# A change to a kernel

A Trainium2 kernel in raw Bass. Each change is traced through the code before it is run; then its result is given, and at the end why.

## The inputs

From the reference program:

~~~python
D_MODEL = 1024
BATCH = 1
SEQ = 1024
DEPTH = 1
MEM_LEN = 256
HEAD_DIM = 64
SB_HEADS = 8
FOX_HEADS = 8
MEM_HEADS = 4
SB_WIDTH = SB_HEADS * HEAD_DIM
FOX_WIDTH = FOX_HEADS * HEAD_DIM
MEM_WIDTH = MEM_HEADS * HEAD_DIM
MIX_WIDTH = SB_WIDTH + FOX_WIDTH + MEM_WIDTH
TOTAL_HEADS = SB_HEADS + FOX_HEADS + MEM_HEADS
IN_WIDTH = 3 * SB_WIDTH + 3 * FOX_WIDTH + FOX_HEADS + MEM_WIDTH + MIX_WIDTH
Q_BLOCK = 128
EPS = 1e-6
kernel_name = "hybrid_stickbreak_fox_memxattn"
_drawn_inputs = setup_inputs
def setup_inputs(seed: int = 0) -> dict:
    key = jax.random.key(seed)
    ks = jax.random.split(key, 11)
    f32 = jnp.float32
    x = jax.random.normal(ks[0], (BATCH, SEQ, D_MODEL), f32)
    mem = jax.random.normal(ks[1], (BATCH, MEM_LEN, D_MODEL), f32)
    norm_w = 1.0 + 0.02 * jax.random.normal(ks[2], (DEPTH, D_MODEL), f32)
    w_in = jax.random.normal(ks[3], (DEPTH, D_MODEL, IN_WIDTH), f32) * D_MODEL ** -0.5
    b_forget = 0.1 * jax.random.normal(ks[4], (DEPTH, FOX_HEADS), f32)
    mem_norm_w = 1.0 + 0.02 * jax.random.normal(ks[5], (DEPTH, D_MODEL), f32)
    w_mem_kv = jax.random.normal(ks[6], (DEPTH, D_MODEL, 2 * MEM_WIDTH), f32) * D_MODEL ** -0.5
    out_norm_w = 1.0 + 0.02 * jax.random.normal(ks[7], (DEPTH, MIX_WIDTH), f32)
    w_out = jax.random.normal(ks[8], (DEPTH, MIX_WIDTH, D_MODEL), f32) * MIX_WIDTH ** -0.5
    final_norm_w = 1.0 + 0.02 * jax.random.normal(ks[9], (D_MODEL,), f32)
    return {"x": x, "mem": mem, "norm_w": norm_w, "w_in": w_in, "b_forget": b_forget,
            "mem_norm_w": mem_norm_w, "w_mem_kv": w_mem_kv, "out_norm_w": out_norm_w,
            "w_out": w_out, "final_norm_w": final_norm_w}
def setup_inputs(seed=0):
    import zlib
    import numpy as np
    out = dict(_drawn_inputs(seed))
    spreads = {}
    factors = {'norm_w': 3.402,
     'b_forget': 3.965,
     'mem_norm_w': 7.793,
     'out_norm_w': 5.732,
     'final_norm_w': 2.849}
    for name, (base, spread) in spreads.items():
        noise = np.random.default_rng([zlib.crc32(name.encode()), seed]).standard_normal(out[name].shape)
        drawn = base * np.exp(spread * noise) if base else spread * noise
        out[name] = __import__('jax').numpy.asarray(drawn.astype(out[name].dtype))
    for name, factor in factors.items():
        out[name] = (out[name] * factor).astype(out[name].dtype)
    return out
~~~

## The kernel

This version passes the check below. Parts that the changes do not touch are left out, as marked.

~~~python
from contextlib import ExitStack
import concourse.bass as bass
from concourse import mybir
ALU = mybir.AluOpType
ACT = mybir.ActivationFunctionType
AX_X = mybir.AxisListType.X
F32 = mybir.dt.float32
F32R = mybir.dt.float32r
I32 = mybir.dt.int32
P = 128
D = 1024
S = 1024
KT = D // P
NB = S // P
HD = 64
NPAIR = 4
MPAIR = 2
MEM = 256
MB = MEM // P
NT_OUT = 2 * NPAIR + MPAIR
FH = 8
CW = 512
EPS = 1e-6
SCALE = HD ** -0.5
LOWEST = -3.0e38
UNITS = 2 * NB
# ... lines 27 to 32 stand in the diff
N_TILES = MEM_TILE0 + 2 * MPAIR + 2 * MPAIR
FIRST_PIECES = 2 * FIRST_TILES
TURN_PIECES = 20
# ... lines 36 to 40 left out
SB_PIECES = [p for j, w in enumerate(["Q", "K", "V", "G0", "G1"]) for p in tile_pieces(w, j)]
FX_PIECES = [p for j, w in enumerate(["Q", "K", "V"]) for p in tile_pieces(w, j)]
LAST_PIECES = ([("memT", None, g, 1) for g in range(4)]
               + [("memK", 0, 0, 4), ("memK", 1, 1, 4), ("memV", 2, 0, 4), ("memV", 3, 1, 4)]
               + tile_pieces("memQ0", 4) + tile_pieces("memQ1", 5) + tile_pieces("memG0", 6))
PIECES = {"sb": SB_PIECES, "fx": FX_PIECES, "last": LAST_PIECES, "mm": tile_pieces("memG1", 7)}
# ... lines 47 to 53 stand in the diff
    pieces, tail = PIECES[kind], TAIL[kind]
    n_steps = STEPS[kind]
    inside = pieces[:len(pieces) - tail]
    total = sum(p[3] for p in inside)
    ends, at = [], 0
    for p in inside:
        at += p[3]
        ends.append(at)
    first, behind = ACTIVE[kind]
    issued = [min(total, max(0, (s + 1 - first) * total // (behind - first))) for s in range(n_steps)]
    parts = [issued[s] - (issued[s - 1] if s else 0) for s in range(n_steps)]
    done = [[q for q, e in enumerate(ends) if (issued[s - 1] if s else 0) < e <= issued[s]] for s in range(n_steps)]
    return parts, done, list(range(len(inside), len(pieces)))
def head_block(u):
    return u // NB, NB - 1 - u % NB
class Causal:
    @staticmethod
    def width(u):
        return (head_block(u)[1] + 1) * P
# ... lines 73 to 76 left out
    def before(u):
        return sum(Causal.count(v) for v in range(u))
class Memory:
    @staticmethod
    def width(u):
        return MEM
# ... lines 83 to 86 left out
    def before(u):
        return u
def spans(width):
    return [(c, min(c + CW, width)) for c in range(0, width, CW)]
def hybrid_layer(nc, x, mem, w_tiles, w_forget, w_out, norm_w, mem_norm_w, out_norm_w, b_forget,
# ... lines 92 to 94 left out
    with ExitStack() as ctx:
        def sb(name, shape, dt=F32):
            return ctx.enter_context(nc.sbuf_tensor(name, shape, dt))
        def sem(name):
            return ctx.enter_context(nc.semaphore(name))
# ... lines 100 to 105 left out
        work = sb("work", [P, 6, S])
        negL = sb("negL", [P, 2, S])
        y = sb("y", [P, NB, 2, HD])
        silu = sb("silu", [P, 2, S])
        diag = sb("diag", [P, 2, P])
# ... lines 111 to 116 left out
        peak = sb("peak", [P, 4 * RING])
        npeak = sb("npeak", [P, 2 * UNITS])
# ... lines 119 to 122 left out
        banks = ctx.enter_context(nc.psum_tensor("banks", [P, 8, CW], F32))
        S_BANK, T_BANK, O_BANK, PJ_BANK = 0, 3, 5, 6
# ... lines 125 to 157 left out
        f_abs, f_exp, f_ln, f_scan, negL_out, negL_in = (sem("f_abs"), sem("f_exp"), sem("f_ln"), sem("f_scan"),
                                                         sem("negL_out"), sem("negL_in"))
        w_hi, w_lo = sem("w_hi"), sem("w_lo")
        piece_ready, piece_hi, piece_done, k_dup = sem("piece_ready"), sem("piece_hi"), sem("piece_done"), sem("k_dup")
        s_ready, sb_read, fx_read = sem("s_ready"), sem("sb_read"), sem("fx_read")
        fail_masked, beta_masked, scanned, sb_p = sem("fail_masked"), sem("beta_masked"), sem("scanned"), sem("sb_p")
        diag_ready, fx_max, fx_p = sem("diag_ready"), sem("fx_max"), sem("fx_p")
        t_ready, t_hi, t_lo, pv_done = sem("t_ready"), sem("t_hi"), sem("t_lo"), sem("pv_done")
# ... lines 166 to 175 left out
        dve_step = sem("dve_step")
# ... lines 177 to 182 left out
        SB_N, LAST_N = 12, 16
        def piece_no(kind, it, q):
            if kind == "sb":
                return it * TURN_PIECES + (FIRST_PIECES + q)
            if kind in ("fx", "last"):
                return it * TURN_PIECES + (FIRST_PIECES + SB_N + q)
            return FIRST_PIECES + (NPAIR - 1) * TURN_PIECES + SB_N + LAST_N + q
# ... lines 190 to 198 left out
        def chunk_no(kind, it, g):
            return it * 48 + g if kind == "sb" else it * 48 + (24 + g) if kind != "mm" else 48 * NPAIR + g
        group_no = chunk_no
# ... lines 202 to 227 left out
        def wait_alone(eng, what, value):
            value = value if isinstance(value, int) else eng.to_reg(value)
            eng.wait_ge(consts_in, 64)
            eng.wait_ge(what, value)
# ... lines 232 to 245 left out
            def phase(kind, it):
                pieces = PIECES[kind]
                if kind == "sb":
                    for h in range(2):
                        sp.dma_start(negL[:, h, :], negL_dram[bass.ds(it * 2 + h, 1), :].broadcast_to((P, S))
                                     ).then_inc(negL_in, 16)
                tiles = 0
                for q, piece in enumerate(pieces):
                    if piece[0] == "memT" and piece[2] == 0:
                        for b in range(MB):
                            sp.dma_start(mem_rows[b], mem[0, b * P:(b + 1) * P, :]).then_inc(mem_in, 16)
                    if closes_tile(piece):
                        n = tile_no(kind, it, piece[1])
                        if kind in ("sb", "fx") or n + 3 < N_TILES:
                            load_tile(n + 3)
                        if piece[0] == "K":
                            copy_keys(target_of(kind), piece_no(kind, it, q))
                        tiles += 1
                        if tiles == 1 and kind in ("fx", "last"):
                            wait(y_out, (it * 2 + 1) * 16)
                if kind == "last":
                    for m, h in ((0, 0), (0, 1), (1, 2), (1, 3)):
                        mine, other = (slice(0, HD), slice(HD, P)) if h % 2 == 0 else (slice(HD, P), slice(0, HD))
                        wait(piece_done, piece_no(kind, it, 4 + m) + 1)
                        sp.dma_start(mem_k[other, h, :, :].bitcast(F32), mem_k[mine, h, :, :].bitcast(F32)).then_inc(k_dup, 16)
                wait(piece_done, piece_no(kind, it, len(pieces) + 1) + 1)
                sp.dma_start(yT_dram[bass.ds(out_tile(kind, it, 0), 1), :, :], silu[:, side_of(kind, 0), :]).then_inc(y_out, 16)
                if kind in ("fx", "last"):
                    wait(y_out, (it * 2 + 2) * 16)
# ... lines 275 to 334 left out
        def _(pe):
# ... lines 336 to 360 left out
            def parts_of(kind, it):
                pieces = PIECES[kind]
# ... lines 363 to 403 left out
            def scores(kind, it, u):
                h, tb = head_block(u)
                geo = geometry(kind)
                q0 = slice(tb * P, (tb + 1) * P)
                if kind == "mm":
                    q = mem_q[:, h, q0]
                    k = mem_k[:, h, :, :]
                else:
                    q = q_of(region_of(kind))[:, h, q0]
                    k = k_of(region_of(kind))[:, h, :, :]
                for i, (c0, c1) in enumerate(spans(geo.width(u))):
                    g = geo.before(u) + i
                    if g >= 3:
                        if kind == "sb":
                            pe.wait_ge(sb_read, it * 24 + (g - 2))
                        elif kind == "mm":
                            pe.wait_ge(fx_p, unit_no(kind, it, g) - 2)
                        else:
                            pe.wait_ge(fx_read, it * 24 + (g - 2))
                    o = banks[:, S_BANK + g % 3, 0:c1 - c0]
                    pe.matmul(o, q, k[:, 0, c0:c1], start=True, stop=False)
                    pe.matmul(o, q, k[:, 1, c0:c1], start=False, stop=True).then_inc(s_ready, 1)
            def transposes(kind, it, u):
                h, tb = head_block(u)
                geo = geometry(kind)
                n_sb = geo.width(u) // P
                if kind == "sb":
                    pe.wait_ge(sb_p, unit_no(kind, it, u) + 1)
                    p = work[:, RING + u % RING, :]
                else:
                    pe.wait_ge(fx_p, unit_no(kind, it, u) + 1)
                    p = work[:, u % RING, :]
                for i in range((n_sb + 3) // 4):
                    g = geo.before(u) + i
                    if g >= 2:
                        pe.wait_ge(t_lo, group_no(kind, it, g) - 1)
                    for s in range(4 * i, min(4 * i + 4, n_sb)):
                        mm = pe.transpose(banks[:, T_BANK + g % 2, (s - 4 * i) * P:(s - 4 * i + 1) * P],
                                          p[:, s * P:(s + 1) * P], ident[:, :])
                    mm.then_inc(t_ready, 1)
            def values(kind, it, u):
                h, tb = head_block(u)
                geo = geometry(kind)
# ... lines 447 to 452 stand in the diff
                for i in range((n_sb + 3) // 4):
                    g = geo.before(u) + i
                    pe.wait_ge(t_lo, group_no(kind, it, g) + 1)
                    for s in range(4 * i, min(4 * i + 4, n_sb)):
                        part = pT[:, g % 3, :, (s - 4 * i) * P:(s - 4 * i + 1) * P]
                        pe.matmul(banks[:, O_BANK, o:o + P], part[:, 0, :], v[:, s, :], start=(s == 0), stop=(s == n_sb - 1))
# ... lines 459 to 478 stand in the diff
                        next(work_left)
                    if T_LAG <= i < N_UNITS[kind] + T_LAG:
# ... lines 481 to 486 stand in the diff
                    project_out(0, range(2 * NPAIR))
                pe.wait_ge(y_ready, pair_no(kind, it) + 1)
                for c in range(2 * pairs_of(kind)):
                    q = len(pieces) + c
                    pe.wait_ge(piece_done, piece_no(kind, it, q) - 1)
                    for b in range(4):
                        mm = pe.transpose(banks[:, bank_of(kind, it, q), b * P:(b + 1) * P],
                                          y_of[c // 2][:, 4 * (c % 2) + b, :, :].rearrange("p h c -> p (h c)"), ident[:, :])
                    mm.then_inc(piece_ready, 1)
            def project_out(m, tiles):
# ... lines 497 to 501 left out
                elif m == 0:
# ... lines 503 to 514 left out
            for c in range(2):
                pe.wait_ge(x_scaled, 4 * (c + 1))
                for k in range(KT):
# ... lines 518 to 520 left out
                    for b in range(4):
                        mm = pe.transpose(banks[:, T_BANK + g % 2, b * P:(b + 1) * P], work[:, b, k * P:(k + 1) * P], ident[:, :])
# ... lines 523 to 525 left out
            for c in range(2):
                tok = slice(c * CW, (c + 1) * CW)
                for k in range(KT):
                    f = slice(k * FH, (k + 1) * FH)
                    o = banks[0:FH, S_BANK + c, :]
# ... lines 531 to 534 left out
            for q in range(FIRST_PIECES):
                if q >= 2:
                    pe.wait_ge(piece_done, q - 1)
# ... lines 538 to 548 stand in the diff
                if m >= 2:
                    project_out(m, range(2 * NPAIR))
                project_out(m, range(2 * NPAIR, NT_OUT))
        @block.scalar
        def _(act):
# ... lines 554 to 556 left out
            def evacuate(kind, it, piece, q_no, bank):
                what, tile, c, _ = piece
                act.wait_ge(piece_ready, q_no + 1)
                src = banks[:, bank, :]
                cols = slice(c * CW, (c + 1) * CW)
                if what == "Q":
                    q = q_of(target_of(kind))
                    act.activation(q[0:HD, 0, cols], src[0:HD], ACT.Copy, scale=SCALE)
                    ins = act.activation(q[HD:P, 1, cols], src[HD:P], ACT.Copy, scale=SCALE)
                elif what == "K":
                    k = k_of(target_of(kind))
                    act.activation(k[0:HD, 0, 0, cols], src[0:HD], ACT.Copy)
                    ins = act.activation(k[HD:P, 1, 0, cols], src[HD:P], ACT.Copy)
                elif what == "V":
                    ins = act.activation(v_of(target_of(kind))[:, 4 * c:4 * c + 4, :, 0:HD],
                                         src.rearrange("p (b h c) -> p b h c", b=4, h=2), ACT.Copy)
                elif what in ("G0", "G1", "memG0", "memG1"):
                    if what in ("memG0", "memG1"):
                        act.wait_ge(y_out, 16 * (2 * NPAIR - 1 + int(what[-1])))
                    ins = act.activation(silu[:, int(what[-1]), cols], src, ACT.Sigmoid)
                elif what == "memT":
                    for i in range(2):
                        k = 2 * c + i
                        ins = act.activation(memT[:, 0, k, :], src[:, i * MEM:(i + 1) * MEM], ACT.Copy, scale=mem_g[:, k:k + 1])
                elif what == "memK":
                    act.activation(mem_k[0:HD, 2 * c, 0, :], src[0:HD, 0:MEM], ACT.Copy)
                    ins = act.activation(mem_k[HD:P, 2 * c + 1, 0, :], src[HD:P, 0:MEM], ACT.Copy)
                elif what == "memV":
                    for b in range(MB):
                        ins = act.activation(mem_v[:, b, 2 * c:2 * c + 2, 0:HD],
                                             src[:, b * P:(b + 1) * P].rearrange("p (h c) -> p h c", h=2), ACT.Copy)
                elif what in ("memQ0", "memQ1"):
                    h = 2 * int(what[-1])
                    act.activation(mem_q[0:HD, h, cols], src[0:HD], ACT.Copy, scale=SCALE)
                    ins = act.activation(mem_q[HD:P, h + 1, cols], src[HD:P], ACT.Copy, scale=SCALE)
                ins.then_inc(piece_hi, 1)
            def evacuate_and_split(kind, it, q):
                pieces = PIECES[kind]
# ... lines 595 to 599 left out
            def sigmoids(it, u):
                h, tb = head_block(u)
                if u >= RING:
                    act.wait_ge(t_ready, it * 48 + Causal.before(u - RING + 1))
                for i, (c0, c1) in enumerate(spans(Causal.width(u))):
                    g = Causal.before(u) + i
                    act.wait_ge(s_ready, chunk_no("sb", it, g) + 1)
                    src = banks[:, S_BANK + g % 3, 0:c1 - c0]
                    act.activation(work[:, u % RING, c0:c1], src, ACT.Sigmoid, scale=-1.0)
                    act.activation(work[:, RING + u % RING, c0:c1], src, ACT.Sigmoid).then_inc(sb_read, 1)
            def exponentials(kind, it, u):
                act.wait_ge(fx_max, unit_no(kind, it, u) + 1)
                h, tb = head_block(u)
                p = work[:, u % RING, 0:geometry(kind).width(u)]
                if kind == "mm":
                    if u >= RING:
                        act.wait_ge(t_ready, group_no(kind, it, u - RING) + 1)
                    act.activation(p, banks[:, S_BANK + u % 3, 0:MEM], ACT.Exp, bias=npeak[:, u:u + 1],
                                   accum_out=rowsum[:, h * NB + tb:h * NB + tb + 1]).then_inc(fx_p, 1)
                else:
                    act.activation(p, p, ACT.Exp, bias=npeak[:, u:u + 1], accum_out=rowsum[:, h * NB + tb:h * NB + tb + 1]).then_inc(fx_p, 1)
            def upper_parts(kind, it, u):
                geo = geometry(kind)
                n_sb = geo.width(u) // P
                for i in range((n_sb + 3) // 4):
                    g = geo.before(u) + i
                    n = min(4, n_sb - 4 * i) * P
                    act.wait_ge(t_ready, group_no(kind, it, g) + 1)
                    if g >= 3:
                        act.wait_ge(pv_done, group_no(kind, it, g) - 2)
                    act.activation(pT[:, g % 3, 0, 0:n], banks[:, T_BANK + g % 2, 0:n],
                                   ACT.Copy).then_inc(t_hi, 1)
            def output_lo(kind, it, half):
                geo = geometry(kind)
                act.wait_ge(pv_done, group_no(kind, it, geo.before(4 * half + 4)))
# ... lines 635 to 638 left out
            def mem_norm(stage):
                if stage == 0:
                    act.wait_ge(mem_in, 16 * MB)
                    for b in range(MB):
                        act.activation(work[:, RING + 2, :], mem_rows[b], ACT.Square, accum_out=rs[:, 2, b:b + 1]).then_inc(mem_ssq, 1)
                        act.wait_ge(mem_ssq, b + 1)
                else:
                    act.wait_ge(mem_rstd, 1)
                    for b in range(MB):
                        act.activation(mem_rows[b], mem_rows[b], ACT.Copy, scale=rs[:, 1, b:b + 1]).then_inc(mem_scaled, 1)
# ... lines 649 to 651 left out
            def y_hi(m):
                act.wait_ge(yb_in[m % 2], 16 * (m // 2 + 1))
                if m >= 2:
# ... lines 655 to 671 stand in the diff
                        y_hi(Y_STEP[i])
                    for q in done[i]:
                        evacuate_and_split(kind, it, q)
                    if T_LAG <= i < N_UNITS[kind] + T_LAG:
# ... lines 676 to 681 stand in the diff
            act.activation(w_parts[:, 0, 0, :], w_raw[:, :], ACT.Copy).then_inc(w_hi, 1)
            for b in range(NB):
                if b < 4:
# ... lines 685 to 687 left out
                act.activation(work[:, 4, :], work[:, b % 4, :], ACT.Square, accum_out=ssq[:, 0, b, 0:1]).then_inc(x_ssq, 1)
                act.wait_ge(x_ssq, b + 1)
                if b % 4 == 3:
                    act.wait_ge(x_rstd, b // 4 + 1)
                    for i in range(4):
                        act.activation(work[:, i, :], work[:, i, :], ACT.Copy, scale=rs[:, 1, b - 3 + i:b - 2 + i]).then_inc(x_scaled, 1)
                    act.wait_ge(consts_in, 64)
                    for k in range(KT):
                        g = (b // 4) * KT + k
                        act.wait_ge(xT_ready, g + 1)
                        act.activation(hT[:, 0, k, (b // 4) * CW:(b // 4 + 1) * CW], banks[:, T_BANK + g % 2, :], ACT.Copy,
                                       scale=in_g[:, k:k + 1]).then_inc(xT_hi, 1)
                if b == 3:
                    split_hi(1, 1)
                    act.wait_ge(wf_in, 16)
                    act.activation(forget_hi, diag[:, 0, 0:KT * FH], ACT.Copy).then_inc(wf_hi, 1)
            act.wait_ge(f_abs, 1)
            act.activation(work[0:FH, 2, :], work[0:FH, 1, :], ACT.Exp, scale=-1.0).then_inc(f_exp, 1)
            act.wait_ge(f_exp, 1)
            act.activation(work[0:FH, 3, :], work[0:FH, 2, :], ACT.Ln, bias=1.0).then_inc(f_ln, 1)
            for q in range(FIRST_PIECES):
# ... lines 709 to 719 stand in the diff
                cols = slice(c % 2 * CW, (c % 2 + 1) * CW)
                act.activation(mem_hl[:, 0, c // 2, cols], silu[:, c // 2, cols], ACT.Copy).then_inc(my_hi, 1)
            for m in range(NB):
# ... lines 723 to 727 left out
                act.activation(squares, res[m % RING], ACT.Square, accum_out=rs[:, 2, 0:1]).then_inc(res_ssq, 1)
        @block.gpsimd
        def _(pool):
            fill_one, fill_zero, fill_lowest = pool.to_reg(1.0), pool.to_reg(0.0), pool.to_reg(LOWEST)
# ... lines 732 to 735 left out
            def masks(it, u):
                h, tb = head_block(u)
                wait_alone(pool, sb_read, it * 24 + Causal.before(u + 1))
                blk = slice(tb * P, (tb + 1) * P)
                f, b = work[:, u % RING, blk], work[:, RING + u % RING, blk]
                pool.affine_select(out=f, in_=f, compare_op=ALU.is_gt, fill=fill_one, base=0, pattern=[[-1, P]],
                                   channel_multiplier=1).then_inc(fail_masked, 1)
                pool.affine_select(out=b, in_=b, compare_op=ALU.is_gt, fill=fill_zero, base=0, pattern=[[-1, P]],
                                   channel_multiplier=1).then_inc(beta_masked, 1)
            def diagonal(kind, it, u):
                h, tb = head_block(u)
                if u >= 2:
                    wait_alone(pool, fx_read, it * 24 + Causal.before(u - 1))
                pool.affine_select(out=diag[:, u % 2, :], in_=negL[:, h, tb * P:(tb + 1) * P], compare_op=ALU.is_ge,
                                   fill=fill_lowest, base=0, pattern=[[-1, P]], channel_multiplier=1).then_inc(diag_ready, 1)
            def maybe_split(kind, it, q):
                pieces = PIECES[kind]
                if closes_tile(pieces[q]):
# ... lines 754 to 772 stand in the diff
            pool.wait_ge(ident_zero, 1)
            pool.affine_select(out=ident[:, :], in_=ident[:, :], compare_op=ALU.not_equal, fill=1.0, base=0,
                               pattern=[[-1, P]], channel_multiplier=1).then_inc(ident_done, 1)
            split_lo(0, 0)
            split_lo(1, 1)
            pool.wait_ge(wf_hi, 1)
# ... lines 779 to 789 stand in the diff
                pool.tensor_tensor(wo_hl[j][:, 1, :], wo_raw[j % 3], wo_hl[j][:, 0, :].bitcast(F32), ALU.subtract).then_inc(wo_lo, 1)
        @block.vector
        def _(dve):
            steps = {"base": 0, "n": 0}
            def link(ins):
                steps["n"] += 1
                ins.then_inc(dve_step, 1)
                dve.wait_ge(dve_step, steps["base"] + steps["n"])
            def rsqrt(v, n, mean, last=None):
                r, half, t = rs[:, 0, 0:n], rs[:, 2, 0:n], rs[:, 1, 0:n]
                link(dve.tensor_scalar(half, v, 1.0 / mean, EPS, ALU.mult, ALU.add))
                link(dve.tensor_scalar(t.bitcast(I32), half.bitcast(I32), 1, None, ALU.logical_shift_right))
                link(dve.tensor_scalar(r.bitcast(I32), t.bitcast(I32), -1.0, float(0x5F3759DF), ALU.mult, ALU.add))
                link(dve.tensor_scalar(half, half, -0.5, None, ALU.mult))
# ... lines 804 to 807 left out
            def evacuate(kind, piece, n_hi, bank):
# ... lines 809 to 814 left out
                if what == "Q":
                    q = q_of(target_of(kind))
                    scaled(q[HD:P, 0, cols], src[0:HD], q[0:HD, 0, cols])
                    ins = scaled(q[0:HD, 1, cols], src[HD:P], q[HD:P, 1, cols])
                elif what == "K":
                    k = k_of(target_of(kind))
                    dve.tensor_tensor(k[0:HD, 0, 1, cols], src[0:HD], k[0:HD, 0, 0, cols].bitcast(F32), ALU.subtract)
                    ins = dve.tensor_tensor(k[HD:P, 1, 1, cols], src[HD:P], k[HD:P, 1, 0, cols].bitcast(F32), ALU.subtract)
                elif what == "V":
                    v = v_of(target_of(kind))[:, 4 * c:4 * c + 4, :, :]
                    ins = dve.tensor_tensor(v[:, :, :, HD:P], src.rearrange("p (b h c) -> p b h c", b=4, h=2),
                                            v[:, :, :, 0:HD].bitcast(F32), ALU.subtract)
                elif what in ("G0", "G1", "memG0", "memG1"):
                    g = silu[:, int(what[-1]), cols]
                    ins = dve.tensor_tensor(g, src, g, ALU.mult)
                elif what == "memT":
                    for i in range(2):
                        k = 2 * c + i
                        ins = dve.scalar_tensor_tensor(out=memT[:, 1, k, :], in0=src[:, i * MEM:(i + 1) * MEM],
                                                       scalar=mem_g[:, k:k + 1], in1=memT[:, 0, k, :].bitcast(F32),
                                                       op0=ALU.mult, op1=ALU.subtract)
                elif what == "memK":
                    dve.tensor_tensor(mem_k[0:HD, 2 * c, 1, :], src[0:HD, 0:MEM], mem_k[0:HD, 2 * c, 0, :].bitcast(F32), ALU.subtract)
                    ins = dve.tensor_tensor(mem_k[HD:P, 2 * c + 1, 1, :], src[HD:P, 0:MEM],
                                            mem_k[HD:P, 2 * c + 1, 0, :].bitcast(F32), ALU.subtract)
                elif what == "memV":
                    for b in range(MB):
                        v = mem_v[:, b, 2 * c:2 * c + 2, :]
                        ins = dve.tensor_tensor(v[:, :, HD:P], src[:, b * P:(b + 1) * P].rearrange("p (h c) -> p h c", h=2),
                                                v[:, :, 0:HD].bitcast(F32), ALU.subtract)
                elif what in ("memQ0", "memQ1"):
                    h = 2 * int(what[-1])
# ... lines 847 to 896 stand in the diff
                        g = geo.before(u) + i
                        n = min(4, n_sb - 4 * i) * P
                        dve.wait_ge(t_hi, group_no(kind, it, g) + 1)
                        part = pT[:, g % 3, :, 0:n]
                        dve.tensor_tensor(part[:, 1, :], banks[:, T_BANK + g % 2, 0:n], part[:, 0, :].bitcast(F32),
                                          ALU.subtract).then_inc(t_lo, 1)
                def output(half):
# ... lines 904 to 906 left out
                    dve.tensor_tensor(o, banks[:, O_BANK, :].rearrange("p (b c) -> p b c", b=4)[:, :, 0:HD], o_tmp[:, :, :],
                                      ALU.add).then_inc(o_read, 1)
                    dve.wait_ge(o_read, half_no(kind, it, half) + 1)
                    if kind != "sb":
                        sums = rowsum[:, half // 2 * NB + b0:half // 2 * NB + b0 + 4]
                        link(dve.reciprocal(rinv[:, :], sums))
# ... lines 913 to 925 stand in the diff
                    for q in done[i]:
                        piece(q)
# ... lines 928 to 938 stand in the diff
                for pair in range(n_pairs):
                    yv = y_of[pair].rearrange("p b h c -> p (b h) c")
                    r = rs[:, 0, UNITS * pair:UNITS * (pair + 1)]
                    ins = dve.tensor_tensor(yv, yv, r.unsqueeze(2).broadcast_to((P, UNITS, HD)), ALU.mult)
                ins.then_inc(y_ready, 1)
                for q in last:
                    piece(q)
                for c in range(2 * n_pairs):
                    q = len(pieces) + c
                    dve.wait_ge(piece_ready, piece_no(kind, it, q) + 1)
                    g = silu[:, side_of(kind, c // 2), c % 2 * CW:(c % 2 + 1) * CW]
                    t = out_tile(kind, it, c // 2)
                    dve.scalar_tensor_tensor(out=g, in0=banks[:, bank_of(kind, it, q), :], scalar=out_g[:, bass.ds(t, 1)], in1=g,
                                             op0=ALU.mult, op1=ALU.mult).then_inc(piece_done, 1)
# ... lines 953 to 956 left out
            for c in range(2):
# ... lines 958 to 964 left out
                for k in range(KT):
# ... lines 966 to 968 left out
                    dve.scalar_tensor_tensor(out=hT[:, 1, k, cols], in0=banks[:, T_BANK + g % 2, :], scalar=in_g[:, k:k + 1],
                                             in1=hT[:, 0, k, cols].bitcast(F32), op0=ALU.mult, op1=ALU.subtract).then_inc(xT_lo, 1)
            u, a, m, one, cum = (work[0:FH, i, :] for i in (0, 1, 4, 2, 5))
            dve.wait_ge(f_logit, 2)
            for c in range(2):
                link(dve.tensor_scalar(u[:, c * CW:(c + 1) * CW], banks[0:FH, S_BANK + c, :], b_f[:, 0:1], None, ALU.add))
            dve.scalar_tensor_tensor(out=a, in0=u, scalar=-1.0, in1=u, op0=ALU.mult, op1=ALU.max).then_inc(f_abs, 1)
            link(dve.tensor_scalar(m, u, -1.0, 0.0, ALU.mult, ALU.max))
            dve.wait_ge(f_ln, 1)
            link(dve.tensor_tensor(m, m, work[0:FH, 3, :], ALU.add))
            link(dve.memset(one, 1.0))
            dve.tensor_tensor_scan(cum, one, m, 0.0, ALU.mult, ALU.add).then_inc(f_scan, 1)
# ... lines 981 to 994 stand in the diff
                cols = slice(c % 2 * CW, (c % 2 + 1) * CW)
                dve.tensor_tensor(mem_hl[:, 1, c // 2, cols], silu[:, c // 2, cols], mem_hl[:, 0, c // 2, cols].bitcast(F32),
                                  ALU.subtract).then_inc(my_lo, 1)
            dve.wait_ge(fin_in, 16)
            for m in range(NB):
                b = m % 2
                r = res[m % RING]
                dve.wait_ge(proj_out, m + 1)
                dve.wait_ge(xb_in[m % RING], 16 * (m // RING + 1))
                dve.tensor_tensor(r, banks[:, 2 * b:2 * b + 2, :].rearrange("p b c -> p (b c)"), r, ALU.add).then_inc(res_sum, 1)
# ... lines 1005 to 1008 left out
                dve.scalar_tensor_tensor(out=r, in0=r, scalar=rs[:, 0, 0:1], in1=final_g, op0=ALU.mult,
                                         op1=ALU.mult).then_inc(res_done, 1)
# ... lines 1011 to 1022 left out
    for it in range(NPAIR):
# ... lines 1024 to 1044 left out
~~~

## The check

Each version is built for the chip and then run in the instruction-level simulator with its race detector on. The run must end, and the outputs must be finite and agree with the reference within bounds. A version can fail by a data race, a semaphore race, a deadlock, NaN or inf, wrong values, a read of memory that it has not written, or a refusal by the build. The simulator fills memory that was never written with NaN and refuses most reads of bytes that still belong to an earlier tile.

## Change 1, to the kernel above

~~~diff
--- before.py
+++ after.py
@@ -27,6 +27,7 @@
 EXP_LAG = 1
 T_LAG, PV_LAG = 2, 3
 RING = 3
+HEAD = 2
 FIRST_TILES = 3
 TURN_TILES = 8
 MEM_TILE0 = FIRST_TILES + TURN_TILES * (NPAIR - 1) + 5
@@ -47,7 +48,7 @@
 TAIL = {"sb": 2, "fx": 2, "last": 2, "mm": 0}
 N_UNITS = {"sb": UNITS, "fx": UNITS, "last": UNITS, "mm": 2 * UNITS}
 STEPS = {k: n + PV_LAG for k, n in N_UNITS.items()}
-ACTIVE = {"sb": (0, STEPS["sb"]), "fx": (0, STEPS["fx"]), "last": (3, STEPS["last"]), "mm": (0, UNITS)}
+ACTIVE = {"sb": (HEAD, STEPS["sb"]), "fx": (HEAD, STEPS["fx"]), "last": (HEAD + 2, STEPS["last"]), "mm": (HEAD, UNITS)}
 WO_STEP = {2: 0, 5: 1, 8: 2, 11: 3, 17: 4, 20: 5, 23: 6, 26: 7, 29: 8, 32: 9}
 Y_STEP = {18: 0, 24: 1}
 def plan(kind):
@@ -447,6 +448,8 @@
                 n_sb = geo.width(u) // P
                 v = mem_v[:, :, h, :] if kind == "mm" else v_of(region_of(kind))[:, :, h, :]
                 half = u // 4
+                if u == 0 and kind in ("sb", "fx", "last"):
+                    pe.wait_ge(piece_done, it * TURN_PIECES + (FIRST_PIECES + (0 if kind == "sb" else 6)))
                 if u % 4 == 0 and half:
                     pe.wait_ge(o_read, half_no(kind, it, half))
                 o = (tb % 4) * P
@@ -459,20 +462,23 @@
                         mm = pe.matmul(banks[:, O_BANK, o:o + HD], part[:, 1, :], v[:, s, 0:HD], start=False,
                                        stop=(s == n_sb - 1), skip_group_check=True)
                     mm.then_inc(pv_done, 1)
-            def phase(kind, it):
-                pieces = PIECES[kind]
-                issue, done, last = plan(kind)
+            def head(kind, it):
                 if kind == "sb":
-                    pe.wait_ge(piece_done, it * TURN_PIECES + FIRST_PIECES)
+                    pe.wait_ge(piece_done, it * TURN_PIECES + (FIRST_PIECES - 4))
                     pe.wait_ge(k_dup, it * 64 + 32)
                 elif kind == "mm":
                     pe.wait_ge(k_dup, NPAIR * 64 + 64)
-                    pe.wait_ge(piece_done, piece_no("last", NPAIR - 1, LAST_N - 1) + 1)
+                    pe.wait_ge(piece_done, piece_no("last", NPAIR - 1, 12))
                 else:
                     pe.wait_ge(k_dup, it * 64 + 64)
-                    pe.wait_ge(piece_done, it * TURN_PIECES + (FIRST_PIECES + 6))
+                    pe.wait_ge(piece_done, it * TURN_PIECES + (FIRST_PIECES + 4))
+                for i in range(HEAD):
+                    scores(kind, it, i)
+            def phase(kind, it, following=None):
+                pieces = PIECES[kind]
+                issue, done, last = plan(kind)
                 work_left = parts_of(kind, it)
-                for i in range(STEPS[kind]):
+                for i in range(HEAD, STEPS[kind]):
                     if i < N_UNITS[kind]:
                         scores(kind, it, i)
                     for _ in range(issue[i]):
@@ -481,6 +487,8 @@
                         transposes(kind, it, i - T_LAG)
                     if PV_LAG <= i:
                         values(kind, it, i - PV_LAG)
+                if following:
+                    head(*following)
                 for _ in work_left:
                     pass
                 if kind == "mm":
@@ -538,11 +546,12 @@
                 for _ in project("QKV"[q // 2], q // 2, (q // 2) % 2, q % 2, PJ_BANK + q % 2):
                     pass
             pe.wait_ge(negL_out, 16)
+            head("sb", 0)
             with pe.Fori(0, NPAIR - 1) as it:
-                phase("sb", it)
-                phase("fx", it)
-            phase("sb", NPAIR - 1)
-            phase("last", NPAIR - 1)
+                phase("sb", it, ("fx", it))
+                phase("fx", it, ("sb", it + 1))
+            phase("sb", NPAIR - 1, ("last", NPAIR - 1))
+            phase("last", NPAIR - 1, ("mm", 0))
             phase("mm", 0)
             project_out(1, range(2 * NPAIR))
             for m in range(NB):
@@ -655,17 +664,22 @@
                     act.wait_ge(proj_out, m - 1)
                 act.activation(y_hl[m % 2][:, 0, :, :], y_raw[m % 2].rearrange("p (j t) -> p j t", j=2 * NPAIR),
                                ACT.Copy).then_inc(yb_hi, 1)
-            def phase(kind, it):
+            def first_parts(kind, it, i):
+                if kind == "sb":
+                    if i < N_UNITS[kind]:
+                        sigmoids(it, i)
+                elif 0 <= i - EXP_LAG < N_UNITS[kind]:
+                    exponentials(kind, it, i - EXP_LAG)
+            def head(kind, it):
+                for i in range(HEAD):
+                    first_parts(kind, it, i)
+            def phase(kind, it, following=None):
                 pieces = PIECES[kind]
                 issue, done, last = plan(kind)
-                for i in range(STEPS[kind]):
-                    if kind == "sb":
-                        if i < N_UNITS[kind]:
-                            sigmoids(it, i)
-                    elif 0 <= i - EXP_LAG < N_UNITS[kind]:
-                        exponentials(kind, it, i - EXP_LAG)
-                    if kind == "last" and i < 2:
-                        mem_norm(i)
+                for i in range(HEAD, STEPS[kind]):
+                    first_parts(kind, it, i)
+                    if kind == "last" and i < HEAD + 2:
+                        mem_norm(i - HEAD)
                     if kind == "mm" and i in WO_STEP:
                         w_out_hi(WO_STEP[i])
                     if kind == "mm" and i in Y_STEP:
@@ -676,6 +690,8 @@
                         upper_parts(kind, it, i - T_LAG)
                     if PV_LAG <= i and (i - PV_LAG) % 4 == 3:
                         output_lo(kind, it, (i - PV_LAG) // 4)
+                if following:
+                    head(*following)
                 for q in last:
                     evacuate_and_split(kind, it, q)
             act.wait_ge(w_in_dma, 16)
@@ -709,11 +725,12 @@
                 evacuate("fx", 0, ("QKV"[q // 2], q // 2, q % 2, 8), q, PJ_BANK + q % 2)
                 if q % 2:
                     split_hi(q // 2 + 2, (q // 2) % 2)
+            head("sb", 0)
             with act.Fori(0, NPAIR - 1) as it:
-                phase("sb", it)
-                phase("fx", it)
-            phase("sb", NPAIR - 1)
-            phase("last", NPAIR - 1)
+                phase("sb", it, ("fx", it))
+                phase("fx", it, ("sb", it + 1))
+            phase("sb", NPAIR - 1, ("last", NPAIR - 1))
+            phase("last", NPAIR - 1, ("mm", 0))
             phase("mm", 0)
             for c in range(2 * MPAIR):
                 act.wait_ge(piece_done, piece_no("mm", 0, len(PIECES["mm"]) + c) + 1)
@@ -754,19 +771,24 @@
                     n = tile_no(kind, it, pieces[q][1])
                     if kind in ("sb", "fx") or n + 2 < N_TILES:
                         split_lo(n + 2, tile_parity(kind, it, pieces[q][1]))
-            def phase(kind, it):
-                pieces = PIECES[kind]
+            def head(kind, it):
+                if kind in ("fx", "last"):
+                    wait_alone(pool, negL_in, it * 32 + 32)
+                for i in range(HEAD):
+                    mask(kind, it, i)
+            def mask(kind, it, i):
+                if kind == "sb" and i < UNITS:
+                    masks(it, i)
+                elif kind in ("fx", "last") and i < UNITS:
+                    diagonal(kind, it, i)
+            def phase(kind, it, following=None):
                 issue, done, last = plan(kind)
-                if kind in ("fx", "last"):
-                    wait_alone(pool, negL_in, (it + 1) * 32)
-                for i in range(STEPS[kind]):
-                    if kind == "sb":
-                        if i < N_UNITS[kind]:
-                            masks(it, i)
-                    elif kind != "mm" and i < UNITS:
-                        diagonal(kind, it, i)
+                for i in range(HEAD, STEPS[kind]):
+                    mask(kind, it, i)
                     for q in done[i]:
                         maybe_split(kind, it, q)
+                if following:
+                    head(*following)
                 for q in last:
                     maybe_split(kind, it, q)
             pool.memset(ident[:, :], 0.0).then_inc(ident_zero, 1)
@@ -779,11 +801,12 @@
             pool.tensor_tensor(forget_lo, diag[:, 0, 0:KT * FH], forget_hi.bitcast(F32), ALU.subtract).then_inc(wf_lo, 1)
             for t in range(FIRST_TILES):
                 split_lo(t + 2, t % 2)
+            head("sb", 0)
             with pool.Fori(0, NPAIR - 1) as it:
-                phase("sb", it)
-                phase("fx", it)
-            phase("sb", NPAIR - 1)
-            phase("last", NPAIR - 1)
+                phase("sb", it, ("fx", it))
+                phase("fx", it, ("sb", it + 1))
+            phase("sb", NPAIR - 1, ("last", NPAIR - 1))
+            phase("last", NPAIR - 1, ("mm", 0))
             phase("mm", 0)
             for j in range(NT_OUT):
                 pool.wait_ge(wo_hi, j + 1)
@@ -847,50 +870,55 @@
                     scaled(mem_q[HD:P, h, cols], src[0:HD], mem_q[0:HD, h, cols])
                     ins = scaled(mem_q[0:HD, h + 1, cols], src[HD:P], mem_q[HD:P, h + 1, cols])
                 ins.then_inc(piece_done, 1)
-            def phase(kind, it):
+            def stick(kind, it, u):
+                w = Causal.width(u)
+                f, b = work[:, u % RING, :], work[:, RING + u % RING, :]
+                dve.wait_ge(fail_masked, it * UNITS + (u + 1))
+                left = f[:, w - 1:0:-1]
+                dve.tensor_tensor_scan(left, left, left, 1.0, ALU.mult, ALU.bypass).then_inc(scanned, 1)
+                dve.wait_ge(beta_masked, it * UNITS + (u + 1))
+                dve.wait_ge(scanned, it * UNITS + (u + 1))
+                dve.tensor_tensor(b[:, 0:w - 1], b[:, 0:w - 1], f[:, 1:w], ALU.mult).then_inc(sb_p, 1)
+            def logits(kind, it, u):
+                h, tb = head_block(u)
+                if u >= RING:
+                    dve.wait_ge(t_ready, group_no(kind, it, Causal.before(u - RING + 1)))
+                dve.wait_ge(diag_ready, it * UNITS + (u + 1))
+                start, n = LOWEST, 4 * (u % RING)
+                for i, (c0, c1) in enumerate(spans(Causal.width(u))):
+                    g = Causal.before(u) + i
+                    wait_alone(dve, s_ready, chunk_no(kind, it, g) + 1)
+                    cuts = [(a, b) for a, b in ((c0, min(c1, tb * P)), (max(c0, tb * P), c1)) if a < b]
+                    for a, b in cuts:
+                        bias = diag[:, u % 2, :] if a == tb * P else negL[:, h, a:b]
+                        ins = dve.tensor_tensor_reduce(out=work[:, u % RING, a:b], in0=banks[:, S_BANK + g % 3, a - c0:b - c0],
+                                                       in1=bias, scale=1.0, scalar=start, op0=ALU.add, op1=ALU.max,
+                                                       accum_out=peak[:, n:n + 1])
+                        start, n = peak[:, n:n + 1], n + 1
+                        if b == c1:
+                            ins.then_inc(fx_read, 1)
+                            wait_alone(dve, fx_read, it * 24 + (g + 1))
+                        else:
+                            steps["n"] += 1
+                            ins.then_inc(dve_step, 1)
+                            wait_alone(dve, dve_step, steps["base"] + steps["n"])
+                dve.tensor_scalar(npeak[:, u:u + 1], start, -1.0, None, ALU.mult).then_inc(fx_max, 1)
+            def mem_max(kind, it, u):
+                dve.wait_ge(s_ready, chunk_no(kind, it, u) + 1)
+                top = peak[:, 4 * (u % RING):4 * (u % RING) + 1]
+                link(dve.reduce_max(top, banks[:, S_BANK + u % 3, 0:MEM], AX_X))
+                dve.tensor_scalar(npeak[:, u:u + 1], top, -1.0, None, ALU.mult).then_inc(fx_max, 1)
+            def rows(kind, it, u):
+                (stick if kind == "sb" else mem_max if kind == "mm" else logits)(kind, it, u)
+            def head(kind, it):
+                for u in range(HEAD):
+                    rows(kind, it, u)
+            def phase(kind, it, following=None):
                 pieces = PIECES[kind]
                 issue, done, last = plan(kind)
                 geo = geometry(kind)
                 def piece(q):
                     evacuate(kind, pieces[q], hi_no(kind, it, q), bank_of(kind, it, q))
-                def stick(u):
-                    w = Causal.width(u)
-                    f, b = work[:, u % RING, :], work[:, RING + u % RING, :]
-                    dve.wait_ge(fail_masked, it * UNITS + (u + 1))
-                    left = f[:, w - 1:0:-1]
-                    dve.tensor_tensor_scan(left, left, left, 1.0, ALU.mult, ALU.bypass).then_inc(scanned, 1)
-                    dve.wait_ge(beta_masked, it * UNITS + (u + 1))
-                    dve.wait_ge(scanned, it * UNITS + (u + 1))
-                    dve.tensor_tensor(b[:, 0:w - 1], b[:, 0:w - 1], f[:, 1:w], ALU.mult).then_inc(sb_p, 1)
-                def logits(u):
-                    h, tb = head_block(u)
-                    if u >= RING:
-                        dve.wait_ge(t_ready, group_no(kind, it, Causal.before(u - RING + 1)))
-                    dve.wait_ge(diag_ready, it * UNITS + (u + 1))
-                    start, n = LOWEST, 4 * (u % RING)
-                    for i, (c0, c1) in enumerate(spans(Causal.width(u))):
-                        g = Causal.before(u) + i
-                        wait_alone(dve, s_ready, chunk_no(kind, it, g) + 1)
-                        cuts = [(a, b) for a, b in ((c0, min(c1, tb * P)), (max(c0, tb * P), c1)) if a < b]
-                        for a, b in cuts:
-                            bias = diag[:, u % 2, :] if a == tb * P else negL[:, h, a:b]
-                            ins = dve.tensor_tensor_reduce(out=work[:, u % RING, a:b], in0=banks[:, S_BANK + g % 3, a - c0:b - c0],
-                                                           in1=bias, scale=1.0, scalar=start, op0=ALU.add, op1=ALU.max,
-                                                           accum_out=peak[:, n:n + 1])
-                            start, n = peak[:, n:n + 1], n + 1
-                            if b == c1:
-                                ins.then_inc(fx_read, 1)
-                                wait_alone(dve, fx_read, it * 24 + (g + 1))
-                            else:
-                                steps["n"] += 1
-                                ins.then_inc(dve_step, 1)
-                                wait_alone(dve, dve_step, steps["base"] + steps["n"])
-                    dve.tensor_scalar(npeak[:, u:u + 1], start, -1.0, None, ALU.mult).then_inc(fx_max, 1)
-                def mem_max(u):
-                    dve.wait_ge(s_ready, chunk_no(kind, it, u) + 1)
-                    top = peak[:, 4 * (u % RING):4 * (u % RING) + 1]
-                    link(dve.reduce_max(top, banks[:, S_BANK + u % 3, 0:MEM], AX_X))
-                    dve.tensor_scalar(npeak[:, u:u + 1], top, -1.0, None, ALU.mult).then_inc(fx_max, 1)
                 def lower_parts(u):
                     n_sb = geo.width(u) // P
                     for i in range((n_sb + 3) // 4):
@@ -913,13 +941,10 @@
                         link(dve.tensor_tensor(o, o, rinv[:, :].unsqueeze(2).broadcast_to((P, 4, HD)), ALU.mult))
                     link(dve.tensor_tensor(o_tmp[:, :, :], o, o, ALU.mult))
                     dve.reduce_sum(ssq[:, pair, b0:b0 + 4, h], o_tmp[:, :, :], AX_X).then_inc(o_done, 1)
-                for i in range(STEPS[kind]):
+                for i in range(HEAD, STEPS[kind]):
                     if i < N_UNITS[kind] and kind != "sb":
-                        if kind == "mm":
-                            mem_max(i)
-                        else:
-                            logits(i)
-                    if kind == "last" and i == 1:
+                        rows(kind, it, i)
+                    if kind == "last" and i == HEAD + 1:
                         dve.wait_ge(mem_ssq, MB)
                         rsqrt(rs[:, 2, 0:MB], MB, D)
                         dve.tensor_copy(rs[:, 1, 0:MB], rs[:, 0, 0:MB]).then_inc(mem_rstd, 1)
@@ -928,11 +953,13 @@
                     if T_LAG <= i < N_UNITS[kind] + T_LAG:
                         lower_parts(i - T_LAG)
                     if i < N_UNITS[kind] and kind == "sb":
-                        stick(i)
+                        rows(kind, it, i)
                     if kind == "mm" and i in Y_STEP:
                         y_lo(Y_STEP[i])
                     if PV_LAG <= i and (i - PV_LAG) % 4 == 3:
                         output((i - PV_LAG) // 4)
+                if following:
+                    head(*following)
                 n_pairs = pairs_of(kind)
                 dve.wait_ge(o_done, half_no(kind, it, N_UNITS[kind] // 4 - 1) + 1)
                 rsqrt(ssq[:, 0:n_pairs, :, :].rearrange("p a b h -> p (a b h)"), UNITS * n_pairs, HD)
@@ -981,14 +1008,15 @@
             for q in range(FIRST_PIECES):
                 evacuate("fx", ("QKV"[q // 2], q // 2, q % 2, 8), q, PJ_BANK + q % 2)
             before_loop = steps["n"]
+            head("sb", 0)
             with dve.Fori(0, NPAIR - 1) as it:
                 steps["base"], steps["n"] = it * TURN_STEPS + before_loop, 0
-                phase("sb", it)
-                phase("fx", it)
+                phase("sb", it, ("fx", it))
+                phase("fx", it, ("sb", it + 1))
                 assert steps["n"] == TURN_STEPS, steps["n"]
             steps["base"], steps["n"] = before_loop + (NPAIR - 1) * TURN_STEPS, 0
-            phase("sb", NPAIR - 1)
-            phase("last", NPAIR - 1)
+            phase("sb", NPAIR - 1, ("last", NPAIR - 1))
+            phase("last", NPAIR - 1, ("mm", 0))
             phase("mm", 0)
             for c in range(2 * MPAIR):
                 dve.wait_ge(my_hi, c + 1)
~~~

### Trace

1. The hunks in order.
 - Constants: `HEAD = 2`. `ACTIVE` starts at 2 (at 4 for "last"), which shifts the piece plan.
 - PE `values`: a new wait on `piece_done` at u == 0.
 - PE `phase`: `head` takes over the entry waits (`k_dup`, and `piece_done` with smaller thresholds) and issues scores 0 and 1 into the S banks. It is called before the previous phase's tail.
 - PE driver: `head("sb", 0)`, and following phases with `it + 1`.
 - ACT: `first_parts` and `head` touch `work`, `rowsum`, `npeak`, `sb_read`, `fx_p`. `mem_norm` moves to steps 2 and 3.
 - Pool: `head` and `mask` touch `work`, `diag`, `negL_in`.
 - DVE: `stick`, `logits`, `mem_max` are hoisted. `head` touches `work`, `peak`, `npeak`, `dve_step`.

2. Plan. For "sb", `issued[s]` is total*(s-1)//17: s=0 clamps to 0, s=1 gives 0, s=2 gives total//17, s=18 gives total. `done[0]` and `done[1]` are empty, so loops from HEAD drop no piece. "mm" with (2, 16) completes at s=15. "last" with (4, 19) starts at s=4 and completes at s=18. `WO_STEP` begins at 2, so no key is lost. Nothing is skipped.

3. Are Q and K ready at the smaller thresholds? Tail 2 means G1 for sb, V for fx, memG0 for last.
 - fx head: `it * TURN_PIECES + (FIRST_PIECES + 4)` = it*20+10. The sb pieces have numbers it*20+6+q, so q=0..3 are done: Q and K.
 - sb head with it+1: it*20+22. The fx pieces start at it*20+18, so Q and K are done again.
 - First sb head: the threshold is 2, and the first pieces are Q,Q,K,K,V,V. This covers only Q. Is K read early? The earlier loop has `pe.wait_ge(piece_done, q - 1)`, which at q=5 is 4, so both K pieces are finished before that projection.
 - mm head: `piece_no("last", NPAIR - 1, 12)` covers q=0..11: memT, memK, memV, memQ. Of `PIECES["last"]`, only memG0 is outstanding.

4. Is V ready for `values`? The wait at u == 0 is it*20+6 for sb and it*20+12 for fx. The first counts the 6 opening pieces, or the prior turn's V and y pieces. The second counts sb q=0..5. Later units follow on the same queue. mm needs no extra wait, since memV is q 6 and 7.

5. Can `k_dup` block a head that now precedes the tail? Copies: 32 at the start, 32 in each sb phase, 32 in each looped fx phase, 64 in last. sb needs it*64+32, fx it*64+64, mm 32+192+32+64 = 320 = `NPAIR * 64 + 64`. In the SP loop the K copy comes when K closes, at q=3, before V or G1. In "last" the four mem copies follow the whole piece loop. Does that loop need memG0? `MEM_TILE0` is 3+24+5 = 32, so `N_TILES` is 40. `tile_no` is left out; with tiles at 32+j, memQ1 and memG0 request 40 and 41, which `n + 3 < N_TILES` refuses. The copies' printed waits name only `piece_no(kind, it, 4 + m) + 1`. The next `k_dup` increments come from K pieces PE issues after the wait, so no other increment can satisfy it early.

6. S banks. Each causal phase has 24 chunks, so a phase restarts at bank 0. Units 0 and 1 (widths 1024 and 896) use g=0..3 in banks 0, 1, 2, 0. The first three have no wait. Do the previous phase's readers still own the banks? From sb: PE `transposes(15)` waited `sb_p`, after `fail_masked`, after Pool's wait on all `sb_read`. From fx or last: it waited `fx_p`, after `fx_max`, after `fx_read`. Both chains precede the head. g=3 waits for one `sb_read` or `fx_read`, supplied by the matching ACT or DVE head.

7. Head against head for deadlock. On PE, ACT, Pool and DVE the order is main loop, following head, old tail.
 - sb: PE scores, ACT `sigmoids`, Pool `masks`, DVE `stick`.
 - fx: PE scores, Pool `diagonal`, DVE `logits`, ACT `exponentials(0)`.
 Units 0 and 1 take no `u >= RING` wait. None of these printed waits needs a tail piece or `y_ready`. Pool's `negL_in` value it*32+32 equals the old (it+1)*32, and SP issues that DMA at sb start. The cycle suspicion closes.

8. `work` slots. sb to fx: DVE writes slots 0 and 1, the f rows. PE reads only slots 3 to 5 in sb, and DVE's own sticks waited for ACT and Pool. fx to sb: ACT writes 0, 1, 3, 4. Slot 0 held unit 15 and slot 1 unit 13, both read by PE transposes. ACT's `upper_parts(15)` waited `t_ready` for the final group, so those reads are complete. Slots 3 and 4 were last read by the earlier sb phase. last to mm: ACT writes slot 0 behind the same wait. At the start, slots 0 to 5 hold the forget calculation; PE waits `negL_out` before `head("sb", 0)`, and ACT writes only after its `s_ready`.

9. O bank, `pT` and T banks at a phase start. `values(0)` runs at step 3, after PE waited the old `y_ready`, which follows DVE's O reads. ACT's `output_lo(3)` waited all old `pv_done`, so `pT` slots 0 to 2 are free. PE's `values(15)` waited the last `t_lo`, so the T banks are free.

10. Small buffers. `diag[0]` and `diag[1]` are rewritten by Pool after the whole intervening sb phase, whose PE and ACT chains follow the old fx reads. `npeak[0]` is rewritten after DVE's `lower_parts(15)`, downstream of every `fx_p`. `rowsum[7]` is rewritten by ACT after the new `fx_max`, which DVE issues after its last `output`. The tail's `rsqrt` uses `ssq` and `rs`, which no head touches.

11. `mem_norm` writes `rs[:, 2, b]` while DVE might still run sb's tail `rsqrt`. Is that ordered? ACT waits `mem_in`; SP issues the mem DMAs only after waiting sb's final y `piece_done`, which DVE increments after that `rsqrt`. At step 3 DVE runs `logits(3)`, which needs `t_ready` 2 within the phase, given by PE at step 2; then it releases `mem_rstd`. memT work begins at step 4. ACT's `exponentials(2)` precedes its wait and needs only `logits(2)`. No cycle.

12. Step counts. `stick` never advances `steps["n"]`, so `head("sb", it + 1)` across the back edge leaves base and n correct. The fx head's logits are counted in the same turn as the fx main units, so each turn still has the same links for `TURN_STEPS`. The mm head links after the integer base is set. The loop's last trip, it=2, runs the sb head for 3, matching `phase("sb", NPAIR - 1)`.

13. Tail memory. While PE's sb head reads Q and K of the region, ACT and DVE still write its V. The `v_of` definition is left out; it is a separate accessor from `q_of` and `k_of`. Tail pieces and y transposes use `bank_of`, also left out; the first pieces use `PJ_BANK + q % 2`, away from banks 0 to 2. Nothing printed shows an overlap.

14. Legality: no new kind of operand appears. Expressions such as (it+1)*20+2 have the affine form of the earlier `(it + 1) * 32`. Whether more register expressions exhaust a register pool is not visible.

15. Weighing: no printed line yields a fault. The riskiest new access is the early score write and `work` rewrite while the old phase drains; `act.wait_ge(t_ready, group_no(kind, it, g) + 1)` in `upper_parts` and the `sb_p`/`fx_p` waits in `transposes` close it. The reduced Q/K threshold is closed by step 3. The forecast is a pass, with the hidden helpers as residual risk.

Verdict before the run: it passes the check (chance of passing: 86 in 100).

### Result

The version passed the check.

## Why change 1 passed

A near version deadlocked:

~~~text
DeadlockException: Deadlock detected!
simulate(): machine quiescent with 10 timeline(s) still parked — deadlock:
  Core 0: PE waits for DVE, DVE waits for PL, PL waits for ACT, ACT waits for PE.
  The program has branches, so an instruction said to be still to come may never run.
  Core 0: PE is stuck at I-9026 (FusedRegOps, just before kernel.py:425): piece_done (Sem126) is 22 and must be >= 24. DVE I-6859 (TensorScalarPtr, kernel.py:837) adds 1 on each pass of its loop, and DVE is stuck in that loop at I-7641; 53 more instructions would add to it.
[cut]
~~~

From that version to this one:

~~~diff
--- before.py
+++ after.py
@@ -465,5 +465,5 @@
             def head(kind, it):
                 if kind == "sb":
-                    pe.wait_ge(piece_done, it * TURN_PIECES + 4)
+                    pe.wait_ge(piece_done, it * TURN_PIECES + (FIRST_PIECES - 4))
                     pe.wait_ge(k_dup, it * 64 + 32)
                 elif kind == "mm":
~~~

The easiest place to break is the early score pair for the next "sb" turn. In `phase("fx", it, ("sb", it + 1))` PE runs `head(*following)` before `for _ in work_left:`, so it has not yet issued the two V pieces that `TAIL` holds back. Any wait in the head may therefore count only pieces before the tail.

In turn 0, `piece_done` reaches 6 from the opening pieces, 18 after the "sb" phase, and 22 after fx Q and K. The V pieces are numbers 22 and 23 and raise it to 24. With it = 1, `it * TURN_PIECES + (FIRST_PIECES - 4)` is 20 + 2 = 22: Q and K exactly, which are all that the scores read.

The near version's `it * TURN_PIECES + 4` asks for 24. Its message says that `piece_done` "is 22 and must be >= 24". PE waits for pieces whose matmuls stand behind that wait on its own queue. The other three are likely in their heads: DVE needs Pool's masks, Pool needs ACT's `sb_read`, ACT needs PE's `s_ready`. That matches the printed cycle. V itself is covered later by the new `piece_done` wait in `values`. The deciding rule comes from the code's issue order, confirmed by the message.

The trace in hindsight. The forecast was right. Step 3 decided it: it counted (it + 1)*20 + 2 = it*20 + 22 against fx pieces starting at it*20 + 18, so the wait needs Q and K only. Step 7 added that no head wait needs a tail piece; the near version's deadlock shows the cost when one does. Recounted: the numbers hold, but the first sentence of step 13 is too wide. In the loop the V matmuls stand behind the head's scores on PE's queue, so ACT and DVE cannot write that V before those scores are done; only at `head("sb", 0)` can the opening V pieces still be in evacuation. The verdict does not change.

Step 5 rested on a guessed `tile_no`, and step 13 on the left-out `v_of` and `bank_of`. The pass settles, for this check, the doubts about V being written during the head, hidden bank overlap, and step 14's register pool. It settles nothing more about the chip.

To carry over. When work of the next phase is hoisted ahead of a phase's tail on an in-order engine, count every wait in it against the increments reachable without that tail. Put the wait for what the tail produces at its later first use.
